# A change to a kernel

A Trainium2 kernel in Tile for eight cores. Each change is traced through the code before it is run; then its result is given, and at the end why.

## The inputs

From the reference program:

~~~python
D_MODEL = 1024
BATCH = 1
SEQ = 256
DEPTH = 1
GRID_W = 64
CTX_LEN = 256
HEAD_DIM = 64
RWKV_WIDTH = D_MODEL
RWKV_HEADS = RWKV_WIDTH // HEAD_DIM
DECAY_LORA = 64
ICLR_LORA = 64
GATE_LORA = 128
GN_EPS = 64e-5
NORM_EPS = 1e-12
CONV_WIDTH = D_MODEL
CONV_GROUPS = CONV_WIDTH // HEAD_DIM
CONV_K = 3
N_EXPERTS = 32
TOP_K = 4
D_FF = D_MODEL
SWIGLU_LIMIT = 7.0
SWIGLU_ALPHA = 1.702
MOE_BLOCK = 256
RMS_EPS = 1e-6
K_OFF = 0
V_OFF = K_OFF + RWKV_WIDTH
DECAY_OFF = V_OFF + RWKV_WIDTH
ICLR_OFF = DECAY_OFF + 2 * DECAY_LORA
STATE_COLS = ICLR_OFF + 2 * ICLR_LORA
R_OFF = STATE_COLS
GLORA_OFF = R_OFF + RWKV_WIDTH
SHIFT_COLS = GLORA_OFF + GATE_LORA
CONV_OFF = SHIFT_COLS
GATE_OFF = CONV_OFF + 3 * CONV_WIDTH
N_IN = GATE_OFF + 2 * D_MODEL
kernel_name = 'hybrid_rwkv7_shortconv_moe_diffusion_block'
~~~

The reference program's inputs, by name, type and shape, before any split over the cores:

~~~text
x: bfloat16 [1, 256, 1024]
c: bfloat16 [1, 1024]
ctx: bfloat16 [1, 256, 1024]
c_ctx: bfloat16 [1024]
w_ada: bfloat16 [1, 1024, 6144]
b_ada: bfloat16 [1, 6144]
norm_pre_mix: bfloat16 [1, 1024]
norm_post_mix: bfloat16 [1, 1024]
norm_pre_ffn: bfloat16 [1, 1024]
norm_post_ffn: bfloat16 [1, 1024]
w_in: bfloat16 [1, 1024, 8576]
mu_shift: bfloat16 [1, 3456]
w0: bfloat16 [1, 2, 1024]
w_decay_up: bfloat16 [1, 2, 64, 1024]
a0: bfloat16 [1, 2, 1024]
w_iclr_up: bfloat16 [1, 2, 64, 1024]
k_k: bfloat16 [1, 1024]
k_a: bfloat16 [1, 1024]
r_k: bfloat16 [1, 16, 64]
w_gate_up: bfloat16 [1, 128, 1024]
ln_x_w: bfloat16 [1, 1024]
ln_x_b: bfloat16 [1, 1024]
conv_w: bfloat16 [1, 3, 1024]
w_out: bfloat16 [1, 1024, 1024]
w_router: bfloat16 [1, 1024, 32]
b_router: bfloat16 [1, 32]
w_exp_in: bfloat16 [1, 32, 1024, 2048]
b_exp_in: bfloat16 [1, 32, 2048]
w_exp_out: bfloat16 [1, 32, 1024, 1024]
b_exp_out: bfloat16 [1, 32, 1024]
~~~

## The kernel

This version passes the check below. Parts that the changes do not touch are left out, as marked.

~~~python
import contextlib
import math
import numpy as np
import concourse.bass as bass
import concourse.tile as tile
from concourse import mybir
BF = mybir.dt.bfloat16
F16 = mybir.dt.float16
F32 = mybir.dt.float32
OP = mybir.AluOpType
AF = mybir.ActivationFunctionType
GROUPS = [list(range(8))]
CEXP = 0.5 * math.exp(-0.5)
LN16 = math.log(16.0)
LN32 = math.log(32.0)
NSLOT = 128
NPRE = 10
NPRE2 = 8
def input_shard_spec():
    a = ("core_a", "core_b", "hbm")
    return {
        "w_ada": (None, None, a), "b_ada": (None, a),
        "w_decay_up": (None, None, None, a), "w_iclr_up": (None, None, None, a),
        "w0": (None, None, a), "a0": (None, None, a),
        "k_k": (None, a), "k_a": (None, a), "r_k": (None, a, None),
        "w_gate_up": (None, None, a), "ln_x_w": (None, a), "ln_x_b": (None, a),
        "conv_w": (None, None, a), "w_out": (None, a, None),
        "w_exp_in": (None, a, None, None), "b_exp_in": (None, a, None),
        "w_exp_out": (None, a, None, None), "b_exp_out": (None, a, None),
    }
# ... lines 31 to 47 left out
def _sel_table():
    t = np.zeros((128, 8), np.float32)
    p = np.arange(128)
    for j in range(4):
        t[:, j] = p % 4 == j
    t[:, 4] = p % 2 == 0
    t[:, 5] = p % 2 == 1
    t[:, 6] = p < 64
    t[:, 7] = p >= 64
    return t
def kernel(tc, ins, outs):
    nc = tc.nc
    V, S, G, T, SY = nc.vector, nc.scalar, nc.gpsimd, nc.tensor, nc.sync
# ... lines 61 to 65 left out
    def cost(eng, o, fast=False):
        if not hasattr(o, "shape"):
            o = o.ap
        n = 1
        for v in o.shape[1:]:
            n *= v
        load[eng] += 0.04 + n * 0.00086 if eng == "S" else 0.06 + n * (0.0006 if fast else 0.00105)
    def tt(eng, o, a, b, op):
        if eng is V:
            cost("V", o, True)
        return eng.tensor_tensor(out=o, in0=a, in1=b, op=op)
    def ts(eng, o, a, s1, op0, s2=None, op1=None):
        if eng is V:
            cost("V", o, True)
        if op1 is None:
            return eng.tensor_scalar(out=o, in0=a, scalar1=s1, scalar2=None, op0=op0)
        return eng.tensor_scalar(out=o, in0=a, scalar1=s1, scalar2=s2, op0=op0, op1=op1)
    def stt(o, a, s, b, op0, op1):
        cost("V", o)
        return V.scalar_tensor_tensor(out=o, in0=a, scalar=s, in1=b, op0=op0, op1=op1)
    def act(o, i, f, **k):
        cost("S", o)
        return S.activation(o, i, f, **k)
    def mm(o, l, r, start=True, stop=True, **k):
        return T.matmul(o, l, r, start=start, stop=stop, **k)
    def evac(o, i, scale=None, eng=None):
        n = 1
        for v in o.shape[1:]:
            n *= v
        if eng == "S" or eng is None and load["S"] + n * 0.00086 <= load["V"] + n * 0.00105:
            cost("S", o)
            return S.activation(o, i, AF.Copy) if scale is None else act(o, i, AF.Copy, scale=scale)
        cost("V", o)
        return V.tensor_copy(o, i) if scale is None else V.tensor_scalar(out=o, in0=i, scalar1=scale, scalar2=None, op0=OP.mult)
    def after(a, b):
        tc.add_manual_dep(a.ins, b.ins.name, mybir.DependencyInfo(mybir.DependencyClass.NoSync, mybir.DependencyReason.DATA), reason="issue order")
    def rebalance():
        load["V"] = load["S"] = 0.0
    w1 = ins["w_exp_in"][0]
    w2 = ins["w_exp_out"][0]
    with tc.tile_pool(name="glob", bufs=1) as gp, tc.tile_pool(name="wexp", bufs=NPRE) as wp, contextlib.ExitStack() as octx:
        cst = gp.tile([128, 20, 128], F16, name="cst")
        ident = cst[:, C_ID, :]
        x2T = gp.tile([128, 8, 32], F32, name="x2T")
        g2n = gp.tile([128, 8], F32, name="g2n")
        h2all = gp.tile([128, 2, 1024], F16, name="h2all")
        gall = gp.tile([128, 2, 4], F32, name="gall")
        wchunks = {}
        def wsrc(e, part):
            if part < 4:
                fo = 1024 * (part % 2) + 512 * (part // 2)
                return w1[e, :, fo:fo + 512] if isinstance(e, int) else w1[e, :, fo:fo + 512].rearrange("o k f -> (o k) f")
            fo = 512 * (part - 4)
            return w2[e, :, fo:fo + 512] if isinstance(e, int) else w2[e, :, fo:fo + 512].rearrange("o k f -> (o k) f")
        def load_chunk(e, part, wp_=None):
            t = (wp_ or wp).tile([128, 8, 512], BF, name="wc", tag="wc")
            SY.dma_start(t[:], wsrc(e, part).rearrange("(k p) f -> p k f", p=128))
            wchunks[e, part] = t
        with contextlib.ExitStack() as mctx:
            mp = mctx.enter_context(tc.tile_pool(name="mix", bufs=1))
            pp = mctx.enter_context(tc.tile_pool(name="psm", bufs=8, space=bass.MemoryType.PSUM))
            mgc = tc.tile_pool(name="mixg", bufs=1, side="right")
            mgp = mgc.__enter__()
            mwc = tc.tile_pool(name="mixw", bufs=1)
            mw_ = mwc.__enter__()
            mac = tc.tile_pool(name="mixa", bufs=1)
            ma = mac.__enter__()
            def bank(dt=F32):
                return pp.tile([128, 512 if dt == F32 else 1024], dt, name="bk", tag="bk")
            prm = mp.tile([128, 128], BF, name="prm")
            rows = {}
            nrow = [0]
            def prow(key, ap, n, eng):
                rows[key] = nrow[0]
                eng.dma_start(prm[nrow[0]:nrow[0] + n, :], ap)
                nrow[0] += n
# ... lines 142 to 145 left out
            wada = ma.tile([128, 8, 768], BF, name="wada", tag="big")
            xt = ma.tile([128, 4, 1024], BF, name="xt")
            xo = mp.tile([32, 1024], BF, name="xo")
            sel = mp.tile([128, 8], F32, name="sel")
            def load_ada(q):
                SY.dma_start(wada[:, 4 * q:4 * q + 4, :],
                             ins["w_ada"][0, 512 * q:512 * q + 512, :].rearrange("(k p) f -> p k f", p=128))
# ... lines 153 to 158 left out
            CC = nrow[0]
# ... lines 160 to 173 left out
            CA = nrow[0]
            wz = {}
            wv = ins["w_in"][0].rearrange("(k p) f -> p k f", p=128)
            wdu = ma.tile([128, 128], BF, name="wdu")
            wiu = ma.tile([128, 128], BF, name="wiu")
            wgu = ma.tile([128, 128], BF, name="wgu")
            def load_z(nm):
                _, off, sh = [b for b in blocks if b[0] == nm][0]
                w = 256 if nm == "lwa" else 128
                t = wz[nm] if nm in wz else (mgp if nm in ("gc", "xin", "ga", "gbr", "gb") else ma).tile([128, 8, w], BF, name="wz_" + nm)
                SY.dma_start(t[:], wv[:, :, bass.ds(off + pid * 128, 128)] if sh else wv[:, :, off:off + w])
                wz[nm] = t
            load_z("k")
            idb = mp.tile([128, 128], BF, name="idb")
            V.tensor_copy(idb[:], ident)
            pc = mp.tile([128, 128], F32, name="pc")
            def col(key, k=0, n=1):
                return pc[:, rows[key] + k:rows[key] + k + n]
            def pcols(a, b):
                pt = bank(BF)
                T.transpose(pt[:, :b], prm[:b, :], idb[:b, :b])
                V.tensor_copy(pc[:, a:b], pt[:, a:b])
            pcols(0, CC)
            sil = ma.tile([128, 8, 2], F16, name="sil")
            tnh = ma.tile([128, 16], F32, name="tnh")
# ... lines 199 to 205 left out
            modm = ma.tile([128, 6, 2], F32, name="modm")
            ts(V, modm[:], psm[:, :12].rearrange("p (i s) -> p i s", s=2), 0.5, OP.mult)
            tt(V, modm[:], modm[:], col("bada", 0, 6).unsqueeze(2).to_broadcast([128, 6, 2]), OP.add)
            moda = gp.tile([128, 8, 12], F32, name="moda")
# ... lines 210 to 213 left out
            gate_t = ma.tile([128, 8, 256], BF, name="wz_lwa")
# ... lines 215 to 232 left out
            NR = nrow[0]
            for c in range(2):
                SY.dma_start(xo[16 * c:16 * c + 16, :], ins["x"][0, bass.ds(pid * 16 + 128 * c, 16), :])
            wo = mp.tile([128, 1024], BF, name="wo")
            SY.dma_start(wo[:], ins["w_out"][0])
            wr = mp.tile([128, 8, 32], BF, name="wr")
            G.dma_start(wr[:], ins["w_router"][0].rearrange("(k p) e -> p k e", p=128))
            br = mp.tile([1, 32], BF, name="br")
# ... lines 241 to 244 left out
            gs = mp.tile([128, 8, 2], F32, name="gs")
            for s_ in range(2):
                gs_inst = stt(gs[:, :, s_], mall[:, 8:16, s_], 1.0, col("npm", 0, 8), OP.add, OP.mult)
            nhalf = mp.tile([128, 8], F32, name="nhalf")
            V.memset(nhalf[:], -0.5)
            ss = mp.tile([128, 4], F32, name="ss")
            junk = ma.tile([128, 1024], F16, name="junk")
            rst = mp.tile([128, 4], F32, name="rst")
            dg = ma.tile([128, 4, 128], F16, name="dg")
            bx = ma.tile([128, 2, 6], F32, name="bx")
            ba = ma.tile([128, 2], F32, name="ba")
# ... lines 256 to 270 left out
            hTx = mgp.tile([128, 8, 256], F16, name="hTx")
            hTc = ma.tile([128, 8, 256], F16, name="hTc")
# ... lines 273 to 278 left out
            def zblock(nm, n, w0=0):
                ps = bank()
                sk = dict(skip_group_check=True)
                for k in range(8):
                    if n == 512:
                        mm(ps[:, :256], wz[nm][:, k, w0:w0 + 128], hTc[:, k, :], k == 0, False, **sk)
                    mm(ps[:, n - 256:n], wz[nm][:, k, w0:w0 + 128], hTx[:, k, :], k == 0 and n == 256, k == 7, **sk)
                return ps
            Dm = {}
            def shift_mats(nm, eng):
                n = 256 if nm in ("r", "lg") else 512
                D = ma.tile([128, 7, 128], F16, name="D_" + nm)
                msc = ma.tile([128, 7], F32, name="msc_" + nm)
# ... lines 292 to 303 left out
            def zraw(nm, n, w0=0, key=None):
                ps = zblock(nm, n, w0)
                z16 = ma.tile([128, 512], F16, name="z16", tag="z16", bufs=3)
                evac(z16[:, :n], ps[:, :n])
                return z16, n, key or nm
            def shift(zz):
                z16, n, nm = zz
                D = Dm[nm]
# ... lines 312 to 325 left out
            hw0 = mp.tile([128, 4], F32, name="hw0")
            ts(V, hw0[:, 0:2], col("w0", 0, 2), 0.5, OP.mult)
            ts(V, hw0[:, 2:4], col("a0", 0, 2), 0.5, OP.mult)
            cka = mp.tile([128, 1], F32, name="cka")
            ts(V, cka[:], col("k_a"), -1.0, OP.mult, 2.0, OP.add)
            bls = mp.tile([128, 2], F32, name="bls")
            V.memset(bls[:, 0:1], -LN16)
            V.memset(bls[:, 1:2], -LN32)
            b16 = mp.tile([128, 1], F32, name="b16")
            V.memset(b16[:], LN16)
            smask = ma.tile([128, 512], F32, name="smask")
# ... lines 337 to 339 left out
            for d in range(2):
                dl = ma.tile([128, 16], F32, name=f"dl{d}")
# ... lines 342 to 344 left out
            k16 = mw_.tile([128, 512], F16, name="k16")
            v16 = mw_.tile([128, 512], F16, name="v16")
            r16 = mw_.tile([128, 256], F16, name="r16")
            la16 = ma.tile([128, 512], F16, name="la16")
            tl16 = ma.tile([128, 512], F16, name="tl16")
            sg16 = ma.tile([128, 256], F16, name="sg16")
            sel2 = sel[:, 6:8]
            scr = ma.tile([128, 6, 512], F32, name="scr", tag="big")
            ep = mp.tile([128, 2, 16], F32, name="ep")
            At, Bt, Kt, Rt, kd2, ex, tas = [], [], [], [], [], [], []
            dcs = {}
            def decay_a(d):
# ... lines 357 to 361 left out
                C = scr[:, 2 + d, :]
# ... lines 363 to 365 left out
                mc = ma.tile([128, 16], F32, name=f"mc{d}")
                lc = ma.tile([128, 16], F32, name=f"lc{d}")
# ... lines 368 to 381 left out
            def decay_b(d):
                C, Dx = dcs[d]
                eA = ma.tile([128, 512], F16, name=f"eA{d}")
                eB = ma.tile([128, 512], F16, name=f"eB{d}")
                eR = ma.tile([128, 256], F16, name=f"eR{d}")
# ... lines 387 to 396 left out
            def iclr(d):
                pa = bank()
                mm(pa[:], wiu[64 * d:64 * d + 64, :], la16[64 * d:64 * d + 64, :])
                ta = ma.tile([128, 512], F16, name=f"ta{d}")
                act(ta[:], pa[:], AF.Tanh, scale=0.5, bias=hw0[:, 2 + d:3 + d])
                kd = mw_.tile([128, 512], F16, name=f"kd{d}")
                act(kd[:], ta[:], AF.Identity, scale=col("k_a"), bias=cka[:])
                tt(V, kd[:], kd[:], k16[:], OP.mult)
                tas.append(ta)
                kd2.append(kd)
# ... lines 407 to 414 left out
            ksq = ma.tile([128, 512], F32, name="ksq")
            act(ksq[:], psk[:], AF.Square, scale=col("k_k"))
            evac(k16[:], psk[:], eng="S")
            kq = ma.tile([128, 512], F16, name="kq")
# ... lines 419 to 424 left out
            kn = mw_.tile([128, 8], F32, name="kn")
# ... lines 426 to 435 left out
            kne = ma.tile([128, 8, 64], F16, name="kne")
# ... lines 437 to 440 left out
            kk16 = mw_.tile([128, 512], F16, name="kk16")
# ... lines 442 to 444 left out
            for d in range(2):
                eA, eB, eR = ex[d]
                at = mw_.tile([128, 512], F16, name=f"at{d}")
                bt = mw_.tile([128, 512], F16, name=f"bt{d}")
                kt = mw_.tile([128, 512], F16, name=f"kt{d}")
                rt = mw_.tile([128, 256], F16, name=f"rt{d}")
# ... lines 451 to 461 left out
            g1n = mp.tile([128, 8], F32, name="g1n")
            tt(V, g1n[:], mall[:, 16:24, 0], col("npo", 0, 8), OP.mult)
            gs2 = mp.tile([128, 8], F32, name="gs2")
# ... lines 465 to 470 left out
            gg = mw_.tile([128, 256], F16, name="gg")
            evac(gg[:], psg[:, :256], eng="S")
            for nm in ("gc", "xin", "gb", "ga", "gbr"):
                raw[nm] = mw_.tile([128, 256], F16, name="raw_" + nm)
            def gate_block(nm):
                psl = zblock(nm, 256)
                if nm in ("ga", "gbr"):
                    act(raw[nm][:], psl[:, :256], AF.Tanh, scale=0.5)
                else:
                    evac(raw[nm][:], psl[:, :256], eng="S")
            epsc = gp.tile([128, 2], F32, name="epsc")
            G.memset(epsc[:, 0:1], 1e-6)
            G.memset(epsc[:, 1:2], 64e-5 / 256)
            dum = gp.tile([128, 2], F32, name="dum")
# ... lines 485 to 491 left out
            cv = mw_.tile([128, 256], F16, name="cv")
            bvl = raw["ga"]
            rb = raw["xin"]
            rkc = mp.tile([128, 1], F32, name="rkc")
            def branch_a():
                u16 = raw["gc"]
                tt(V, u16[:], u16[:], raw["xin"][:], OP.mult)
                ts(V, cv[:], u16[:], col("conv", 1), OP.mult)
                stt(cv[:, 1:], u16[:, :255], col("conv", 0), cv[:, 1:], OP.mult, OP.add)
            def branch_b():
                u16 = raw["gc"]
                stt(cv[:, :255], u16[:, 1:], col("conv", 2), cv[:, :255], OP.mult, OP.add)
                tt(V, cv[:], raw["gb"][:], cv[:], OP.mult)
                stt(cv[:], raw["gbr"][:], 1.0, cv[:], OP.add, OP.mult)
            def branch_c():
                stt(gg[:], raw["ga"][:], 1.0, gg[:], OP.add, OP.mult)
                ts(V, rkc[:], col("r_k"), 0.25, OP.mult)
                tt(V, rb[:], kd2[0][:, 256:], kd2[1][:, 256:], OP.add)
                stt(rb[:], rb[:], rkc[:], r16[:], OP.mult, OP.mult)
            def branch_d():
                psb = bank()
                mm(psb[:, :256], cst[:, C_BLK, :], rb[:])
                tt(V, bvl[:], psb[:, :256], v16[:, 256:], OP.mult)
                stt(bvl[:], bvl[:], col("ln_x_b"), gg[:], OP.add, OP.mult)
                tt(V, cv[:], cv[:], bvl[:], OP.add)
                ts(V, gg[:], gg[:], col("ln_x_w"), OP.mult)
            mac.__exit__(None, None, None)
            mkc = tc.tile_pool(name="mixk", bufs=1, reuse_waits="tile")
            mk_ = mkc.__enter__()
            mbc = tc.tile_pool(name="mixb", bufs=1, reuse_waits="tile")
            mb_ = mbc.__enter__()
            RHS = mk_.tile([128, 2, 2, 4, 128], F16, name="RHS")
            Btok = mk_.tile([128, 2, 4, 128], F16, name="Btok")
            Ktok = mk_.tile([128, 2, 4, 128], F16, name="Ktok")
            Vtok = mk_.tile([128, 4, 128], F16, name="Vtok")
            def tok_v():
                pv = bank(F16)
                for i in range(4):
                    T.transpose(pv[:, 128 * i:128 * i + 128], v16[:, 128 * i:128 * i + 128], ident)
                evac(Vtok[:].rearrange("p i c -> p (i c)"), pv[:, :512], eng="S")
            def tok(d, which):
                src = (At, Bt, Kt)[which][d]
                pv = bank(F16)
                for i in range(4):
                    T.transpose(pv[:, 128 * i:128 * i + 128], src[:, 128 * i:128 * i + 128], ident)
                if which == 0:
                    evac(RHS[:, :, d, :, 0:64], pv[:, :512].rearrange("p (i h c) -> p h i c", i=4, h=2), eng="S")
                else:
                    evac((None, Btok, Ktok)[which][:, d, :, :].rearrange("p i c -> p (i c)"), pv[:, :512], eng="S")
            rebalance()
            nWZ = mk_.tile([128, 2, 2, 4, 128], F16, name="nWZ")
            PT = mk_.tile([128, 2, 2, 2, 128], F16, name="PT")
            QT = mk_.tile([128, 2, 2, 2, 128], F16, name="QT")
            GT = mk_.tile([128, 2, 2, 128], F16, name="GT")
            M16 = mk_.tile([128, 2, 16, 64], F16, name="M16")
            N16 = mk_.tile([128, 2, 16, 64], F16, name="N16")
            S0 = mk_.tile([128, 2, 16, 64], F16, name="S0")
            I4 = ident.unsqueeze(1).to_broadcast([128, 4, 128])
            sk = dict(skip_group_check=True)
            def cm(c0, flip=False):
                m_ = cst[:, c0 + 1:c0 - 1:-1, :] if flip else cst[:, c0:c0 + 2, :]
                return m_.unsqueeze(2).to_broadcast([128, 2, 2, 128])
            def masked(o, ps, c0, flip=False, eng=V):
                return tt(eng, o, ps, cm(c0, flip), OP.mult)
            def v4(ps):
                return ps[:].rearrange("p (d i c) -> p d i c", d=2, i=2)
            def qn(ap4):
                return ap4.rearrange("p d i c -> p (d i c)")
            def q4(t, q):
                return t[:, q // 2, q % 2, :]
            units = {}
            def tl4(nm, ph, h, bufs=1):
                return mb_.tile([128, 2, 2, 128], F16, name=f"{nm}{h}{ph}", tag=f"{nm}{h}{ph}", bufs=bufs)
            def unit_a(ph, h):
# ... lines 566 to 581 left out
                X = tl4("X", ph, h, 2)
                tt(G, X[:].rearrange("p d i c -> p (d i) c"), X1[:].rearrange("p d i c -> p (d i) c"), I4, OP.add)
                units.setdefault(ph, {})[h] = [Lm, X1, X, None, ofs]
            def unit_of(ph, h, lv):
                masked(units[ph][h][4][lv][:], units[ph][h][0][:], C_OFF + 2 + 2 * lv, eng=G)
            def unit_t(ph, h):
                u = units[ph][h]
                psT = bank(F16)
                for q in range(4):
                    T.transpose(psT[:, 128 * q:128 * q + 128], q4(u[1], q), ident)
                Y = tl4("Y", ph, h, 2)
                tt(V, Y[:].rearrange("p d i c -> p (d i) c"), psT[:, :512].rearrange("p (q c) -> p q c", q=4), I4, OP.add)
                u[3] = Y
            def unit_b(ph, h):
                hs = slice(64 * h, 64 * h + 64)
                psB = bank()
                for q in range(4):
                    d, ii = q // 2, q % 2
                    sl = slice(128 * (2 * ph + ii), 128 * (2 * ph + ii) + 128)
                    mm(psB[:, 128 * q:128 * q + 128], Kt[d][hs, sl], At[d][hs, sl])
                Bm = tl4("Bm", ph, h)
                masked(Bm[:], v4(psB), C_STR, flip=True)
                return Bm
            def unit_v(ph, h, Bm):
                hs = slice(64 * h, 64 * h + 64)
                psV = bank()
                for q in range(4):
                    mm(psV[:, 64 * q:64 * q + 64], q4(Bm, q), Vtok[:, 2 * ph + q % 2, hs])
                evac(RHS[:, h, :, 2 * ph:2 * ph + 2, 64:128], psV[:, :256].rearrange("p (d i c) -> p d i c", d=2, i=2))
            def level_e(ph, lv):
                for h in range(2):
                    u = units[ph][h]
                    psE = bank()
                    for q in range(4):
                        mm(psE[:, 128 * q:128 * q + 128], q4(u[4][lv], q), q4(u[3], q))
                    E = tl4("E", ph, h, 1)
                    tt(V, E[:].rearrange("p d i c -> p (d i) c"), psE[:].rearrange("p (q c) -> p q c", q=4), I4, OP.add)
                    u.append(E)
            def level_xy(ph, lv):
                for h in range(2):
                    u = units[ph][h]
                    E = u.pop()
                    X = u[2]
# ... lines 625 to 637 left out
            def apply_t(ph):
                for h in range(2):
                    Y = units[ph][h][3]
                    psW = bank()
                    for q in range(4):
                        mm(psW[:, 128 * q:128 * q + 128], q4(Y, q), RHS[:, h, q // 2, 2 * ph + q % 2, :])
                    evac(nWZ[:, h, :, 2 * ph:2 * ph + 2, :], psW[:].rearrange("p (d i c) -> p d i c", d=2, i=2), -1.0)
            def pq(h):
                hs = slice(64 * h, 64 * h + 64)
                psP, psQ = bank(), bank()
                for q in range(4):
                    d, ii = q // 2, q % 2
                    sl = slice(256 + 128 * ii, 384 + 128 * ii)
                    rs = slice(128 * ii, 128 * ii + 128)
                    mm(psP[:, 128 * q:128 * q + 128], Bt[d][hs, sl], Rt[d][hs, rs])
                    mm(psQ[:, 128 * q:128 * q + 128], Kt[d][hs, sl], Rt[d][hs, rs])
                masked(PT[:, h], v4(psP), C_INC)
                masked(QT[:, h], v4(psQ), C_INC)
# ... lines 656 to 670 left out
            def chain(step):
                for d in range(2):
# ... lines 673 to 683 left out
                    else:
                        act(S0[:, d, cn, :], pS[:, :64], AF.Copy, scale=ep[:, d, c:c + 1])
            def gt():
                psG = bank()
                for d in range(2):
                    mm(psG[:, 256 * d:256 * d + 256], ident, Rt[d][:], d == 0, False, **sk)
                for h in range(2):
                    hs = slice(64 * h, 64 * h + 64)
                    for q in range(4):
                        d, ii = q // 2, q % 2
                        mm(psG[hs, 128 * q:128 * q + 128], nWZ[:, h, d, 2 + ii, 0:64], PT[:, h, d, ii, :], False, True, **sk)
                evac(GT[:].rearrange("p d i c -> p (d i c)"), psG[:])
# ... lines 696 to 742 left out
            apply_t(1)
            mbc.__exit__(None, None, None)
            gate_block("gbr")
            mgc.__exit__(None, None, None)
            act(dum[:, 0:1], raw["gbr"][:, 0:1], AF.Abs_reciprocal_sqrt)
            wp2 = octx.enter_context(tc.tile_pool(name="wexp2", bufs=NPRE2, side="right", reuse_waits="tile"))
            for e, p_ in order[NPRE:NPRE + NPRE2]:
# ... lines 750 to 759 left out
            def y_intra(h, ii):
                hs = slice(64 * h, 64 * h + 64)
                for d in range(2):
                    mm(pyv[h][:, ii, :], QT[:, h, d, ii, :], Vtok[:, 2 + ii, hs], d == 0 and ii == 0, False, **sk)
                    mm(pyv[h][:, ii, :], PT[:, h, d, ii, :], nWZ[:, h, d, 2 + ii, 64:128], False, False, **sk)
            def y_state(step):
                for d in range(2):
                    c = orders[d][step] - 8
                    ii, j = c // 4, c % 4
                    for h in range(2):
                        hs = slice(64 * h, 64 * h + 64)
                        mm(pyv[h][32 * j:32 * j + 32, ii, :], GT[hs, d, ii, 32 * j:32 * j + 32], S0[hs, d, 8 + c, :],
                           False, step == 15 and d == 1, tile_position=(64 * h, 32 * j), **sk)
            fill = [gt, lambda: (y_intra(0, 0), y_intra(0, 1), branch_a()), lambda: (y_intra(1, 0), y_intra(1, 1), branch_b()), branch_c, branch_d]
            for step in range(8, 15):
                chain(step)
                if fill:
                    fill.pop(0)()
                else:
                    for s_ in ([8, 9, 10, 11, 12] if step == 13 else [step - 1]):
                        y_state(s_)
            y_state(14)
            y_state(15)
            bst = mk_.tile([128, 2, 2, 6], F32, name="bst")
            bag = mk_.tile([128, 2, 2, 2], F32, name="bag")
            rsd = mk_.tile([128, 2, 2], F32, name="rsd")
            yn = mk_.tile([128, 2, 128], F16, name="yn")
# ... lines 787 to 789 left out
            for ii in range(2):
                for h in range(2):
                    V.bn_aggr(bag[:, ii, h, :], bst[:, ii, h, :])
            act(rsd[:], bag[:, :, :, 1], AF.Abs_reciprocal_sqrt, bias=epsc[:, 1:2])
            for ii in range(2):
                for h in range(2):
                    ts(V, yn[:, ii, 64 * h:64 * h + 64], pyv[h][:, ii, :], bag[:, ii, h, 0:1], OP.subtract, rsd[:, ii, h:h + 1], OP.mult)
            pyt = bank(F16)
            for ii in range(2):
                T.transpose(pyt[:, 128 * ii:128 * ii + 128], yn[:, ii, :], ident)
            mg = mp.tile([128, 256], F16, name="mg")
            tt(V, mg[:], pyt[:, :256], gg[:], OP.mult)
            tt(V, mg[:], mg[:], cv[:], OP.add)
            mkc.__exit__(None, None, None)
            mwc.__exit__(None, None, None)
            md_ = mctx.enter_context(tc.tile_pool(name="mixc", bufs=1, reuse_waits="tile"))
            mo_ = octx.enter_context(tc.tile_pool(name="moei", bufs=1, side="right", reuse_waits="tile"))
            binT = mo_.tile([128, 4, 128], BF, name="binT")
            G.memset(binT[:], 0.0)
            SY.dma_start(binT[:16], ins["b_exp_in"][0].rearrange("e (r p) -> r e p", p=128))
            boT = mo_.tile([128, 4, 128], BF, name="boT")
            G.memset(boT[:], 0.0)
            SY.dma_start(boT[:8], ins["b_exp_out"][0].rearrange("e (r p) -> r e p", p=128))
            idb16 = mo_.tile([128, 16], BF, name="idb16")
            G.tensor_copy(idb16[:], cst[:, C_ID, :16])
            gsu = [mo_.tile([128, 3, 512], F16, name=f"gsu{i}") for i in range(2)]
            yTs = mo_.tile([128, 8, NSLOT], F16, name="yTs")
            for t_ in gsu + [yTs]:
                G.memset(t_[:], 0.0)
            mxs = md_.tile([128, 8, 8, 32], F16, name="mxs")
            mxr = md_.tile([128, 8, 256], F16, name="mxr")
# ... lines 821 to 829 left out
            xoT = md_.tile([128, 8, 32], F32, name="xoT")
# ... lines 831 to 834 left out
            def colrms(pool, pbank, src, nm):
                sq = pool.tile([128, 256], BF, name="sq" + nm)
                act(sq[:], src, AF.Square)
                p1 = pbank()
                for k in range(8):
                    mm(p1[:, :32], cst[:, C_ONE, :], sq[:, 32 * k:32 * k + 32], k == 0, k == 7)
                rc = pool.tile([128, 32], F32, name="rc" + nm)
                act(rc[:], p1[:, :32], AF.Abs_reciprocal_sqrt, scale=1.0 / 1024, bias=epsc[:, 0:1])
                return rc, rc[:].unsqueeze(1).to_broadcast([128, 8, 32])
            def kb(ap):
                return ap.unsqueeze(2).to_broadcast([128, 8, 32])
            pmx = bank()
            for r in range(8):
                mm(pmx[:, :256], ident, mxr[:, r, :], r == 0, r == 7)
            pmv = pmx[:, :256].rearrange("p (k t) -> p k t", k=8)
            _, rb1 = colrms(md_, bank, pmx[:, :256], "a")
            tt(V, x2T[:], pmv, kb(g1n[:]), OP.mult)
            tt(V, x2T[:], x2T[:], rb1, OP.mult)
            tt(V, x2T[:], x2T[:], xoT[:], OP.add)
            rc2, rb2 = colrms(md_, bank, x2T[:].rearrange("p k t -> p (k t)"), "b")
            h2T = md_.tile([128, 8, 32], F32, name="h2T")
            tt(V, h2T[:], x2T[:], kb(gs2[:]), OP.mult)
            tt(V, h2T[:], h2T[:], rb2, OP.mult)
            tt(V, h2T[:], h2T[:], kb(sh2), OP.add)
            h2h = md_.tile([128, 8, 32], F16, name="h2h")
            h2l = md_.tile([128, 8, 32], F16, name="h2l")
            V.tensor_copy(h2h[:], h2T[:])
            tt(V, h2l[:], h2T[:], h2h[:], OP.subtract)
            pl = bank()
            mm(pl[:32, :32], cst[0:1, C_ONE, :32], br[:], True, False)
            for k in range(8):
                mm(pl[:32, :32], h2h[:, k, :], wr[:, k, :], False, False)
            for k in range(8):
                mm(pl[:32, :32], h2l[:, k, :], wr[:, k, :], False, k == 7)
            ptk = bank(F16)
            for k in range(8):
                T.transpose(ptk[:32, 128 * k:128 * k + 128], h2h[:, k, :], ident)
            h2o = md_.tile([32, 1024], F16, name="h2o")
            act(h2o[:], ptk[:32, :], AF.Copy)
            act(dum[0:32, 1:2], h2o[:, 0:1], AF.Exp, scale=0.0)
            pwm = bank()
            for _ in range(14):
                mm(pwm[:], ident, cst[:, 0:4, :].rearrange("p a b -> p (a b)"))
            lg = md_.tile([32, 32], F32, name="lg")
            mx8 = md_.tile([32, 8], F32, name="mx8")
            gte = md_.tile([32, 32], F32, name="gte")
            msk = md_.tile([32, 32], F32, name="msk")
            gsm = md_.tile([32, 1], F32, name="gsm")
            V.tensor_copy(lg[:], pl[:32, :32])
            V.max(mx8[:], lg[:])
            ts(V, gte[:], lg[:], mx8[:, 0:1], OP.subtract)
            ts(V, msk[:], lg[:], mx8[:, 3:4], OP.is_ge)
            act(gte[:], gte[:], AF.Exp)
            act(dum[0:32, 0:1], gte[:, 0:1], AF.Sigmoid, scale=0.0)
            tt(V, gte[:], gte[:], msk[:], OP.mult)
            V.reduce_sum(gsm[:], gte[:], axis=mybir.AxisListType.X)
            V.reciprocal(gsm[:], gsm[:])
            ts(V, gte[:], gte[:], gsm[:], OP.mult)
            with tc.collective(replica_groups=GROUPS, shared_outs=[gall[:], h2all[:]], sems=2, stream="rt") as cc:
                for c in range(2):
                    cc.remote_dma_broadcast_einops(h2all[:, c, :], h2o[16 * c:16 * c + 16, :], remote_sem=cc.sems[1], repeat="R p f -> S (R p) f")
                for c in range(2):
                    cc.remote_dma_broadcast_einops(gall[:, c, :], gte[16 * c:16 * c + 16, :], remote_sem=cc.sems[0], rearrange="R p (S e) -> S (R p) e")
                cc.wait_inc(cc.sems[0], 32, acquire=[gall[:]])
                cc.wait_inc(cc.sems[1], 32, acquire=[h2all[:]])
        with tc.tile_pool(name="moe", bufs=1, reuse_waits="tile") as ep_, tc.tile_pool(name="pse", bufs=1, space=bass.MemoryType.PSUM) as pq:
            rebalance()
            def bank2(dt=F32):
                return pq.tile([128, 512 if dt == F32 else 1024], dt, name="bq", tag="bq", bufs=2)
            pxt = [pq.tile([128, 512], F32, name=f"pxt{i}") for i in range(2)]
            pgt = [pq.tile([128, 512], F32, name=f"pgt{i}") for i in range(4)]
            for e, p_ in order[NPRE + NPRE2:]:
                load_chunk(e, p_)
            msk4 = ep_.tile([128, 2, 4], F16, name="msk4")
            ts(V, msk4[:], gall[:], 0.0, OP.is_gt)
            pp_ = bank2()
            for c in range(2):
                mm(pp_[:, 8:12], cst[:, C_ONE, :], msk4[:, c, :], c == 0, c == 1)
            mm(pp_[:, 0:4], cst[:, C_TRI, :], msk4[:, 0, :])
            mm(pp_[:, 4:8], cst[:, C_TRI, :], msk4[:, 1, :], True, False)
            mm(pp_[:, 4:8], cst[:, C_ONE, :], msk4[:, 0, :], False, True)
            cnt = ep_.tile([1, 5], mybir.dt.int32, name="cnt")
            ts(V, cnt[:, 0:4], pp_[0:1, 8:12], float(NSLOT), OP.min, 1.0, OP.max)
            V.tensor_reduce(cnt[:, 4:5], pp_[0:1, 8:12], axis=mybir.AxisListType.X, op=OP.max)
            for _ in range(4):
                mm(pgt[0][:], ident, cst[:, 0:4, :].rearrange("p a b -> p (a b)"))
            ET = mybir.EngineType
            engs = [ET.PE, ET.DVE, ET.Activation, ET.SP, ET.Pool]
            loads, nreg = nc.values_load_multi_w_load_instructions(cnt[0:1, 0:5], engines=engs, min_val=0, max_val=256, skip_runtime_bounds_check_because="clamped to 1..128; the fifth is a count of 256 tokens")
            cmax = nreg[4]
            def shapes(e):
                one, slots, four = cregs[T]
                return T.move_shape([T.shape_register(3 * e + i) for i in range(3)],
                                    [[(one, nreg[e]), (one, one), (one, one), (one, one)],
                                     [(one, nreg[e]), (slots, four), (one, one), (one, one)],
                                     [(0, nreg[e]), (one, four), (one, one), (one, one)]])
            def shapes2(e):
                for q_ in (V, S):
                    one, slots, four = cregs[q_]
                    q_.move_shape([q_.shape_register(e)], [[(one, nreg[e]), (slots, four), (one, one), (one, one)]])
            shapes(0)
            def dv(q_, e, ap):
                return ap.rearrange("p (f s) -> p f s", f=4).shape_from_register(q_.shape_register(e))
            pos = ep_.tile([128, 2, 4], F32, name="pos")
            stt(pos[:].rearrange("p c e -> p (c e)"), pp_[:, :8], 1.0, msk4[:].rearrange("p c e -> p (c e)"), OP.add, OP.mult)
            ts(V, pos[:], pos[:], -1.0, OP.add)
            Sel = ep_.tile([128, 2, 4, NSLOT], BF, name="Sel")
            SelT = ep_.tile([128, 4, 256], F16, name="SelT")
            iota = cst[:, C_IOTA, :]
            def select(e, p_):
                for c in range(2):
                    i_ = ts(V, Sel[:, c, e, :], iota, p_(c), OP.is_equal)
                return i_
            def select_t(e):
                sg = ep_.tile([128, 2, NSLOT], F16, name="SelG", tag="SelG", bufs=2)
                pt_ = bank2(F16)
                for c in range(2):
                    ts(V, sg[:, c, :], iota, pos[:, c, e:e + 1], OP.is_equal, gall[:, c, e:e + 1], OP.mult)
                    T.transpose(pt_[:, 128 * c:128 * c + 128], sg[:, c, :], ident)
                evac(SelT[:, e, :], pt_[:, :256], eng="S")
            ye = ep_.tile([128, 4, 1024], F16, name="ye")
            xes = {}
            def gather(e):
                xe = ep_.tile([128, 8, NSLOT], BF, name="xe", tag="xe", bufs=2)
                sr = T.shape_register(3 * e)
                for hf in range(2):
                    for kk in range(4):
                        k = 4 * hf + kk
                        for c in range(2):
                            mm(pxt[hf][:, 128 * kk:128 * kk + 128].shape_from_register(sr), h2all[:, c, 128 * k:128 * k + 128], Sel[:, c, e, :].shape_from_register(sr), c == 0, c == 1, **sk)
                    q_, ov = (V, S)[hf], xe[:, 4 * hf:4 * hf + 4, :].rearrange("p k s -> p (k s)")
                    if hf == 0:
                        V.tensor_copy(dv(V, e, ov), dv(V, e, pxt[hf][:]))
                    else:
                        S.activation(dv(S, e, ov), dv(S, e, pxt[hf][:]), AF.Copy)
                xes[e] = xe
            acs = {}
            def gate_up(e, hf):
                xe = xes[e]
                if hf == 0:
                    acs[e] = ep_.tile([128, 8, NSLOT], BF, name="ac", tag="ac", bufs=2)
                s1, s2, s3 = (T.shape_register(3 * e + i) for i in range(3))
                g_, s_, u_ = (gsu[hf][:, i, :] for i in range(3))
                for w in range(2):
                    pg = pgt[2 * hf + w]
                    qt = 2 * w + hf
                    mm(pg[:].rearrange("p (f s) -> p f s", f=4).shape_from_register(s2), binT[:, e, :], idb16[:, 4 * qt:4 * qt + 4].unsqueeze(2).to_broadcast([128, 4, 128]).shape_from_register(s3), True, False, **sk)
                    for ff in range(4):
                        for k in range(8):
                            mm(pg[:, 128 * ff:128 * ff + 128].shape_from_register(s1), wchunks[e, 2 * hf + w][:, k, 128 * ff:128 * ff + 128], xe[:, k, :].shape_from_register(s1), False, k == 7, **sk)
                    if w == 0:
                        ts(V, dv(V, e, g_), dv(V, e, pg[:]), 7.0, OP.min)
                        S.activation(dv(S, e, s_), dv(S, e, g_), AF.Sigmoid, scale=1.702)
                    else:
                        ts(V, dv(V, e, u_), dv(V, e, pg[:]), 7.0, OP.min, -7.0, OP.max)
                        ts(V, dv(V, e, u_), dv(V, e, u_), 1.0, OP.add)
                tt(V, u_, u_, g_, OP.mult)
                tt(V, acs[e][:, 4 * hf:4 * hf + 4, :].rearrange("p k s -> p (k s)"), u_, s_, OP.mult)
            def down(e):
                sr = T.shape_register(3 * e)
                for n in range(2):
# ... lines 996 to 1003 left out
                    if n == 0:
                        V.tensor_copy(dv(V, e, ov), dv(V, e, py[:]))
                    else:
                        S.activation(dv(S, e, ov), dv(S, e, py[:]), AF.Copy)
            def down_t(e):
                for n in range(2):
                    pt_ = bank2(F16)
                    for dd in range(4):
                        T.transpose(pt_[:, 128 * dd:128 * dd + 128], yTs[:, 4 * n + dd, :], ident)
                    evac(ye[:, e, 512 * n:512 * n + 512], pt_[:, :512], eng="VS"[n])
            wp2_row = ep_.tile([1, 2048], BF, name="brow", tag="y4")
            borow = ep_.tile([1, 1024], BF, name="borow", tag="z2")
            after(loads[1], select(0, lambda c: pos[:, c, 0:1]))
            shapes2(0)
            gather(0)
# ... lines 1019 to 1023 left out
            def rest():
                wb = [p_.tile([128, 8, 512], BF, name="wc", tag="wc") for p_ in (wp, wp, wp, wp, wp2, wp2)]
                sc, sd = (wp2.tile([128, 4096], F16, name="wc", tag="wc") for _ in range(2))
                brow = wp2_row[:]
                with tc.For_i(0, 4, 1) as ei:
# ... lines 1029 to 1033 left out
                    pg2 = ep_.tile([128, 2, 2], F32, name="pg2")
# ... lines 1035 to 1037 left out
                    sg2 = sc[:, 256:512].rearrange("p (c s) -> p c s", c=2)
                    sT2, xe, ac = sc[:, 512:768], sc[:, 1024:2048].rearrange("p (k s) -> p k s", k=8), sd[:, 0:1024]
                    acT, y2 = sd[:, 1024:2048], sd[:, 2048:3072]
                    pt_ = bank2(F16)
                    for c in range(2):
                        ts(V, s2[:, c, :], iota, pg2[:, 0, c:c + 1], OP.is_equal)
                        ts(V, sg2[:, c, :], s2[:, c, :], pg2[:, 1, c:c + 1], OP.mult)
                        T.transpose(pt_[:, 128 * c:128 * c + 128], sg2[:, c, :], ident)
                    V.tensor_copy(sT2, pt_[:, :256])
                    for hf in range(2):
                        for kk in range(4):
                            for c in range(2):
                                mm(pxt[hf][:, 128 * kk:128 * kk + 128], h2all[:, c, 512 * hf + 128 * kk:512 * hf + 128 * kk + 128], s2[:, c, :], c == 0, c == 1)
                        V.tensor_copy(xe[:, 4 * hf:4 * hf + 4, :].rearrange("p k s -> p (k s)"), pxt[hf][:])
                    for hf in range(2):
                        for w in range(2):
                            fo = 1024 * w + 512 * hf
                            mm(pgt[2 * hf + w][:], cst[0:1, C_ONE, :], brow[:, fo:fo + 512], True, False)
                            for k in range(8):
                                mm(pgt[2 * hf + w][:], xe[:, k, :], wb[2 * hf + w][:, k, :], False, k == 7)
                        g_, u_ = sc[:, 2048:2560], sc[:, 2560:3072]
                        t_ = sc[:, 3072:3584]
                        ts(V, g_, pgt[2 * hf][:], 7.0, OP.min)
                        act(t_, g_, AF.Tanh, scale=0.851)
                        ts(V, u_, pgt[2 * hf + 1][:], 7.0, OP.min, -7.0, OP.max)
                        stt(u_, u_, 1.0, g_, OP.add, OP.mult)
                        stt(ac[:, 512 * hf:512 * hf + 512], t_, 1.0, u_, OP.add, OP.mult)
                    pt_ = bank2(F16)
                    for f in range(8):
                        T.transpose(pt_[:, 128 * f:128 * f + 128], ac[:, 128 * f:128 * f + 128], ident)
                    V.tensor_copy(acT, pt_[:])
                    for n in range(2):
                        py_ = bank2()
                        mm(py_[:], cst[0:1, C_ONE, :], borow[:, 512 * n:512 * n + 512], True, False)
                        for f in range(8):
                            mm(py_[:], acT[:, 128 * f:128 * f + 128], wb[4 + n][:, f, :], False, f == 7)
                        ts(V, y2[:, 512 * n:512 * n + 512], py_[:], 0.5, OP.mult)
                    for dp in range(4):
                        pf = bank2()
                        for dd in range(2):
                            dt = 2 * dp + dd
                            mm(pf[:, 256 * dd:256 * dd + 256], y2[:, 128 * dt:128 * dt + 128], sT2)
                        fv = fxs[:, :, 2 * dp:2 * dp + 2, :].rearrange("p s d (c q) -> p (d c) s q", c=2)
                        tt(V, fv, pf[:].rearrange("p (j s q) -> p j s q", j=4, s=8), fv, OP.add)
# ... lines 1082 to 1095 left out
            fxs = ep_.tile([128, 8, 8, 32], F16, name="fxs", tag="x4")
# ... lines 1097 to 1103 left out
            down_t(3)
            act(dum[0:32, 0:1], dum[0:32, 1:2], AF.Abs_reciprocal_sqrt)
            for dp in range(4):
                pf = pcm[dp]
# ... lines 1108 to 1113 left out
            fxr = ep_.tile([128, 8, 256], F16, name="fxr", tag="y4")
# ... lines 1115 to 1118 left out
            for r in range(8):
                mm(pmx[:, :256], ident, fxr[:, r, :], r == 0, r == 7)
            _, rb3 = colrms(ep_, bank2, pmx[:, :256], "c")
            fo_ = ep_.tile([128, 8, 32], F32, name="fo_")
            tt(V, fo_[:], pmx[:, :256].rearrange("p (k t) -> p k t", k=8), kb(g2n[:]), OP.mult)
            tt(V, fo_[:], fo_[:], rb3, OP.mult)
            ob = ep_.tile([128, 8, 32], BF, name="ob")
            tt(V, ob[:], fo_[:], x2T[:], OP.add)
            idb2 = ep_.tile([128, 128], BF, name="idb2")
            V.tensor_copy(idb2[:], ident)
            oo = ep_.tile([32, 1024], BF, name="oo", tag="z2")
            for hf in range(2):
                pt_ = bank2(BF)
                for k in range(4):
                    T.transpose(pt_[:32, 128 * k:128 * k + 128], ob[:, 4 * hf + k, :], idb2[:])
                evac(oo[:, 512 * hf:512 * hf + 512], pt_[:32, :512], eng="SV"[hf])
            oall = ep_.tile([128, 2, 1024], BF, name="oall", tag="x4")
            with tc.collective(replica_groups=GROUPS, shared_outs=[oall[:]], sems=1, stream="out") as cc:
# ... lines 1137 to 1141 left out
~~~

## The check

Each version is built for the chip and then run in the instruction-level simulator with its race detector on. The run must end, and the outputs must be finite and agree with the reference within bounds. A version can fail by a data race, a semaphore race, a deadlock, NaN or inf, wrong values, a read of memory that it has not written, or a refusal by the build. The simulator fills memory that was never written with NaN and refuses most reads of bytes that still belong to an earlier tile. Tile gives a tile its slot at its first write; tiles of one tag take their slots in the order in which the code first writes them, while other ready work may be reordered; a deadlock over slots is found when the kernel is built.

## Change 1, to the kernel above

~~~diff
--- before.py
+++ after.py
@@ -843,6 +843,14 @@
                 return rc, rc[:].unsqueeze(1).to_broadcast([128, 8, 32])
             def kb(ap):
                 return ap.unsqueeze(2).to_broadcast([128, 8, 32])
+            wide = cst[:, 0:4, :].rearrange("p a b -> p (a b)")
+            wr32 = md_.tile([128, 8, 32], F32, name="wr32")
+            V.tensor_copy(wr32[:], wr[:])
+            def warm(n, t_=None):
+                t_ = bank() if t_ is None else t_
+                for _ in range(n):
+                    mm(t_[:], ident, wide)
+            warm(10)
             pmx = bank()
             for r in range(8):
                 mm(pmx[:, :256], ident, mxr[:, r, :], r == 0, r == 7)
@@ -857,39 +865,29 @@
             tt(V, h2T[:], h2T[:], rb2, OP.mult)
             tt(V, h2T[:], h2T[:], kb(sh2), OP.add)
             h2h = md_.tile([128, 8, 32], F16, name="h2h")
-            h2l = md_.tile([128, 8, 32], F16, name="h2l")
-            V.tensor_copy(h2h[:], h2T[:])
-            tt(V, h2l[:], h2T[:], h2h[:], OP.subtract)
+            act(h2h[:], h2T[:], AF.Copy)
+            act(dum[0:32, 1:2], rc2[0:32, 0:1], AF.Exp, scale=0.0)
             pl = bank()
             mm(pl[:32, :32], cst[0:1, C_ONE, :32], br[:], True, False)
             for k in range(8):
-                mm(pl[:32, :32], h2h[:, k, :], wr[:, k, :], False, False)
-            for k in range(8):
-                mm(pl[:32, :32], h2l[:, k, :], wr[:, k, :], False, k == 7)
+                mm(pl[:32, :32], h2T[:, k, :], wr32[:, k, :], False, k == 7)
             ptk = bank(F16)
             for k in range(8):
                 T.transpose(ptk[:32, 128 * k:128 * k + 128], h2h[:, k, :], ident)
-            h2o = md_.tile([32, 1024], F16, name="h2o")
-            act(h2o[:], ptk[:32, :], AF.Copy)
-            act(dum[0:32, 1:2], h2o[:, 0:1], AF.Exp, scale=0.0)
-            pwm = bank()
-            for _ in range(14):
-                mm(pwm[:], ident, cst[:, 0:4, :].rearrange("p a b -> p (a b)"))
-            lg = md_.tile([32, 32], F32, name="lg")
+            warm(16)
             mx8 = md_.tile([32, 8], F32, name="mx8")
             gte = md_.tile([32, 32], F32, name="gte")
-            msk = md_.tile([32, 32], F32, name="msk")
             gsm = md_.tile([32, 1], F32, name="gsm")
-            V.tensor_copy(lg[:], pl[:32, :32])
-            V.max(mx8[:], lg[:])
-            ts(V, gte[:], lg[:], mx8[:, 0:1], OP.subtract)
-            ts(V, msk[:], lg[:], mx8[:, 3:4], OP.is_ge)
+            h2o = md_.tile([32, 1024], F16, name="h2o")
+            V.max(mx8[:], pl[:32, :32])
+            ts(V, gte[:], pl[:32, :32], mx8[:, 0:1], OP.subtract)
+            act(h2o[:, 0:512], ptk[:32, 0:512], AF.Copy)
             act(gte[:], gte[:], AF.Exp)
-            act(dum[0:32, 0:1], gte[:, 0:1], AF.Sigmoid, scale=0.0)
-            tt(V, gte[:], gte[:], msk[:], OP.mult)
+            act(dum[0:32, 0:1], gsm[:], AF.Sigmoid, scale=0.0)
+            V.tensor_copy(h2o[:, 512:], ptk[:32, 512:])
+            stt(gte[:], pl[:32, :32], mx8[:, 3:4], gte[:], OP.is_ge, OP.mult)
             V.reduce_sum(gsm[:], gte[:], axis=mybir.AxisListType.X)
-            V.reciprocal(gsm[:], gsm[:])
-            ts(V, gte[:], gte[:], gsm[:], OP.mult)
+            ts(V, gte[:], gte[:], gsm[:], OP.divide)
             with tc.collective(replica_groups=GROUPS, shared_outs=[gall[:], h2all[:]], sems=2, stream="rt") as cc:
                 for c in range(2):
                     cc.remote_dma_broadcast_einops(h2all[:, c, :], h2o[16 * c:16 * c + 16, :], remote_sem=cc.sems[1], repeat="R p f -> S (R p) f")
@@ -1058,10 +1056,10 @@
                         g_, u_ = sc[:, 2048:2560], sc[:, 2560:3072]
                         t_ = sc[:, 3072:3584]
                         ts(V, g_, pgt[2 * hf][:], 7.0, OP.min)
-                        act(t_, g_, AF.Tanh, scale=0.851)
+                        act(t_, g_, AF.Sigmoid, scale=1.702)
                         ts(V, u_, pgt[2 * hf + 1][:], 7.0, OP.min, -7.0, OP.max)
                         stt(u_, u_, 1.0, g_, OP.add, OP.mult)
-                        stt(ac[:, 512 * hf:512 * hf + 512], t_, 1.0, u_, OP.add, OP.mult)
+                        tt(V, ac[:, 512 * hf:512 * hf + 512], t_, u_, OP.mult)
                     pt_ = bank2(F16)
                     for f in range(8):
                         T.transpose(pt_[:, 128 * f:128 * f + 128], ac[:, 128 * f:128 * f + 128], ident)
@@ -1071,7 +1069,7 @@
                         mm(py_[:], cst[0:1, C_ONE, :], borow[:, 512 * n:512 * n + 512], True, False)
                         for f in range(8):
                             mm(py_[:], acT[:, 128 * f:128 * f + 128], wb[4 + n][:, f, :], False, f == 7)
-                        ts(V, y2[:, 512 * n:512 * n + 512], py_[:], 0.5, OP.mult)
+                        V.tensor_copy(y2[:, 512 * n:512 * n + 512], py_[:])
                     for dp in range(4):
                         pf = bank2()
                         for dd in range(2):
~~~

### Trace

Step 1. The hunks in order.
- Hunk 1, after `kb`: adds `wide` (a view of `cst[:, 0:4, :]`, 512 F16 columns), a new `md_` tile `wr32` [128, 8, 32] F32 copied from `wr`, a helper `warm` that takes a `bank()` (tag "bk", bufs=8) and writes it with n matmuls, and `warm(10)`.
- Hunk 2a: `h2l` goes; `h2h` is now cast on ScalarE. The Exp dummy moves earlier and reads `rc2[0:32, 0:1]`. The router product becomes one fp32 loop over `h2T` and `wr32` into `pl`.
- Hunk 2b: `pwm` becomes `warm(16)`. `lg` and `msk` go. `mx8`, `gte` and the mask read `pl` in PSUM. `h2o` is filled in two halves by two engines. The Sigmoid dummy reads `gsm[:]`. The reciprocal and multiply become a divide.
- Hunk 3, in `rest`: Tanh with factor 0.851 becomes Sigmoid with 1.702, and the `stt` becomes a `tt`.
- Hunk 4: `y2` is copied without 0.5.

Step 2. `warm` and its banks. `t_ = bank() if t_ is None else t_`, then `mm(t_[:], ident, wide)`. The output is [128, 512] F32, 2 KiB per partition, one bank. The operands are F16 from `cst`, 128 stationary columns and 512 moving columns. Each matmul has start=True, so every trip overwrites: trips 0, 5 and 9 do the same thing. Does a never-read bank hold its slot? Its last accessor is its last matmul, and the release depends only on accessors. `pmx`, the `p1` of each `colrms`, `pl` and `ptk` follow with their own slots among eight, and none of them needs `warm` to wait for a later reader. The removed `pwm` had the same life. Closed by `mm(t_[:], ident, wide)` being the only access.

Step 3. `wr32`. The writer is `V.tensor_copy(wr32[:], wr[:])`, SBUF BF to SBUF F32, all 8 x 32 elements. `wr` is filled by `G.dma_start(wr[:], ...)` far earlier, in pool `mp`, which closes only with `mctx`. So every byte read by `wr32[:, k, :]` for k = 0, 3 and 7 is written under that name. Growth in `md_` is 1 KiB less the 512 bytes of `h2l` and the small `lg` and `msk`; no sum is needed.

Step 4. The router product. `mm(pl[:32, :32], cst[0:1, C_ONE, :32], br[:], True, False)` opens the group. Then k = 0 adds with start False, and k = 7 adds with stop True. Is an fp32 pair legal? `h2T[:, k, :]` is [128, 32] F32 and `wr32[:, k, :]` is [128, 32] F32, so both operands agree in width, and the output is fp32 in one bank. The Bass notes say a matmul loads fp32 weights itself. The opening matmul touches the same 32 partitions and 32 columns as the later ones, so its cleared and set bits cover what the later ones add to. The value is the same as the split sum `h2h + h2l`, with less rounding. Does `h2T` exist whole? `tt(V, h2T[:], h2T[:], kb(sh2), OP.add)` is its last write. Closed.

Step 5. `act(h2h[:], h2T[:], AF.Copy)` writes all of `h2h` before the transposes read it. The Exp dummy reads `rc2[0:32, 0:1]`; `colrms` returns `rc`, written by `act(rc[:], p1[:, :32], ...)` over 128 partitions and 32 columns. The dummy writes `dum[0:32, 1:2]`, whose later reader is `act(dum[0:32, 0:1], dum[0:32, 1:2], AF.Abs_reciprocal_sqrt)`. With scale 0.0 the value is exp(0), finite. It is an ordered read of written bytes.

Step 6. `V.max(mx8[:], pl[:32, :32])` takes one PSUM input. `ts(V, gte[:], pl[:32, :32], mx8[:, 0:1], OP.subtract)` takes one PSUM tensor and an SBUF pointer scalar. `stt(gte[:], pl[:32, :32], mx8[:, 3:4], gte[:], OP.is_ge, OP.mult)` takes one PSUM tensor, a pointer scalar and one SBUF tensor. The Trainium skill's PSUM page allows at most one tensor input from PSUM for VectorE and does not count pointer scalars, so all three are within the rule. `gte` after Exp holds exp(l - max); the mask is 1 for the top four, since column 3 of `mx8` is the fourth maximum.

Step 7. `h2o`. ScalarE writes columns 0:512 from `ptk[:32, 0:512]` and VectorE writes 512:1024 from `ptk[:32, 512:]`. `ptk` is F16 with 1024 columns, one 2 KiB bank, so two engines read one bank and quadrant, which the same page calls a collision if simultaneous. The Tile notes say same-bank pairs of two engines within a tensor are serialised. Both halves together cover what `h2o[16 * c:16 * c + 16, :]` sends. The suspicion ends there.

Step 8. The Sigmoid dummy: `act(dum[0:32, 0:1], gsm[:], AF.Sigmoid, scale=0.0)`. Who writes `gsm` before this? `gsm = md_.tile([32, 1], F32, name="gsm")` is a fresh tile. Accesses in code order after it: `V.max(mx8...)`, `ts(... gte ...)`, `act(h2o[:, 0:512] ...)`, `act(gte ...)`, then this read of `gsm[:]`. The first write is `V.reduce_sum(gsm[:], gte[:], ...)`, three lines later, and the last access is the divide. In the previous version the dummy read `gte[:, 0:1]`, written one line above. Does scale 0.0 avoid the read? No: the operand is still streamed through scale * in, and zero times NaN is NaN.

Step 9. Could reordering put the reduce first? Dependencies follow code order: the dummy reads `gsm` and the reduce writes it afterwards, a write after a read, so the reduce is held behind the dummy. No earlier tile of that name supplies bytes either, since `gsm` is created once in `mixc`. A slot there is either never written or holds an earlier pool's bytes. On every schedule the ScalarE read meets memory without its tile's data.

Step 10. The divide: `ts(V, gte[:], gte[:], gsm[:], OP.divide)` has `gsm` as a [32, 1] pointer scalar, written just above. It equals multiplying by the reciprocal. The Trainium skill does not say whether this operator is legal in that slot, but it names an iterative divide among VectorE's ALU operations.

Step 11. Hunks 3 and 4. The old form gives (tanh(0.851g) + 1) * u, which is 2 * sigmoid(1.702g) * u, halved at `y2`. The new form gives sigmoid(1.702g) * u with no halving. Both agree after the down product. `borow` enters that product with weight `cst[0:1, C_ONE, :]`, and under the old form it was halved with the rest; how `borow` is filled is in the left-out lines of `rest`, so its scale stays unsettled, and likewise that of `brow`.

Step 12. Weighing. The bank use, fp32 product, PSUM reads and split `h2o` close. The read of `gsm[:]` before its only producer is certain on every schedule and precedes the expert part, so it ranks above the unsettled bias scale. The expected failure is a read of unwritten or stale bytes at the Sigmoid dummy; a refusal at build over a tile with no slot is the lesser possibility.

Verdict before the run: it reads memory that it has not written, or goes out of bounds (chance of passing: 4 in 100).

### Result

The version read memory that it had not written, or went out of bounds.

~~~text
concourse.bass_interp.WorkerFailure: Worker process crashed during simulation: 1 (exit code 1), 2 (exit code 1), 3 (exit code 1), 4 (exit code 1), 5 (exit code 1), 6 (exit code 1), 7 (exit code 1), 8 (exit code 1)
Worker 1 raised RuntimeError: Attempt to read data for sbuf tensor gsm_1999 (id: 252) accessed memory that's potentially conflicting with
- gg_706 (line 471, id: 120)
(The other workers' errors are in this exception's `raised`, and on stderr.)
~~~

## Trying a fix

Step 8 found it: the Sigmoid dummy reads `gsm[:]` before `V.reduce_sum` first writes it. The message's sbuf tensor `gsm_1999` (id 252) is that tile, and `gg_706` (id 120) is the closed `mixw` pool's `gg`, whose bytes still lie there. The dummy needs a written operand; `gte[:, 0:1]`, just written by the Exp, supplies one.

~~~diff
--- before.py
+++ after.py
@@ -884,5 +884,5 @@
             act(h2o[:, 0:512], ptk[:32, 0:512], AF.Copy)
             act(gte[:], gte[:], AF.Exp)
-            act(dum[0:32, 0:1], gsm[:], AF.Sigmoid, scale=0.0)
+            act(dum[0:32, 0:1], gte[:, 0:1], AF.Sigmoid, scale=0.0)
             V.tensor_copy(h2o[:, 512:], ptk[:32, 512:])
             stt(gte[:], pl[:32, :32], mx8[:, 3:4], gte[:], OP.is_ge, OP.mult)
~~~

`gte` is written whole by the subtract and the Exp, so the dummy reads finite bytes, and the masking `stt` waits for that read. No space is added. What stays open is what the first fault may have hidden: the divide with a pointer scalar, the fp32 router product, and in `rest` the scale of `borow` and `brow`, whose fill is left out. The one-line restore itself carries almost no risk. Chance of passing: 80 in 100.

The patched version stopped with an error in the simulator.

~~~text
concourse.bass_interp.WorkerFailure: Worker process crashed during simulation: 1 (exit code 1), 2 (exit code 1), 3 (exit code 1), 4 (exit code 1), 5 (exit code 1), 6 (exit code 1), 7 (exit code 1), 8 (exit code 1)
Worker 1 raised NotImplementedError: DVE TensorScalarPtr wait:S[DVE_88]>=207 out=[dt.float32@gte_1998_set:[[32, 32], [1, 32]]] in=[dt.float32@gte_1998_set:[[32, 32], [1, 32]], dt.float32@gsm_1999_set:[[1, 32], [1, 1]]] op0=AluOpType.divide reverse0=False op1=AluOpType.bypass reverse1=False apply_transpose=False is_tensor_scalar_addr=False is_scalar_tensor_tensor=False is_tensor_tensor_scan=False negate_second_output=False  update:S[DVE_88]++1 layer=timed_kernel: divide has no VectorE implementation on trn2 (neuron-cc rejects it); use GpSimd
(The other workers' errors are in this exception's `raised`, and on stderr.)
~~~

### A second try, on top of the first

The first try's cause was right and its fault is gone: the dummy's read of `gsm` is no longer there, and another fault that it hid shows. The message names a DVE TensorScalarPtr with output and first input `gte_1998` [32, 32], pointer operand `gsm_1999` [32, 1] and op0 divide, and says that divide has no VectorE implementation on trn2. That is `ts(V, gte[:], gte[:], gsm[:], OP.divide)`, which the change put in place of a reciprocal and a multiply. Step 10 had left its legality open. No other printed line uses `OP.divide`. The repair has to supply `gte` divided by its row sum with supported operations. GpSimd, which the message suggests, would also reach these SBUF tiles, but the `V.reciprocal` and `OP.mult` pair is the form in the passing version and keeps the work on VectorE.

~~~diff
--- before.py
+++ after.py
@@ -888,5 +888,6 @@
             stt(gte[:], pl[:32, :32], mx8[:, 3:4], gte[:], OP.is_ge, OP.mult)
             V.reduce_sum(gsm[:], gte[:], axis=mybir.AxisListType.X)
-            ts(V, gte[:], gte[:], gsm[:], OP.divide)
+            V.reciprocal(gsm[:], gsm[:])
+            ts(V, gte[:], gte[:], gsm[:], OP.mult)
             with tc.collective(replica_groups=GROUPS, shared_outs=[gall[:], h2all[:]], sems=2, stream="rt") as cc:
                 for c in range(2):
~~~

Both instructions ran in the passing version on the same shapes, and `gsm` is written by `V.reduce_sum` just before. The row sum is at least 1, since the largest logit contributes exp(0), so the reciprocal is finite. No tile is added. The earlier router instructions have now run in the simulator without an error; their values are not yet compared. What remains is that comparison, the later expert part, and the bias scale in `rest`, whose fill is left out. Chance of passing: 86 in 100.

The patched version passed the check.

The run confirms that the two faults were all that stopped the version; the patched version was not run on a chip. The patch cures both. It gives up the change's `gsm` operand and its divide, and keeps the rest. The masking `stt` again waits for the dummy's read of `gte`; a dummy on `mx8[:, 0:1]`, already written by `V.max`, would avoid that wait. No hunk was tested alone.

## Why change 1 failed

The rule for the first message comes from the stated check: the simulator refuses most reads of bytes that still belong to an earlier tile, and a tile owns its bytes only from its first write. Before the change the dummy's operand was `gte[:, 0:1]`, which the Exp had already written.

On a chip the dummy would process stale bytes. Its result lands in `dum[0:32, 0:1]`, which no printed line reads as a value; the later dummy reads column 1. The gates use the `gsm` that `reduce_sum` writes. By the printed code only the checker objects to this read (not run on a chip).

The second fault is of another kind. Its rule comes from the second message: VectorE on trn2 has no divide as the operator of such an instruction, and neuron-cc rejects it. Before the change `V.reciprocal` and a multiply gave the quotient without that operator.

The trace in hindsight. Step 8 decided the first fault by asking who writes `gsm` before the dummy, and step 9 closed reordering. Step 12's lesser possibility, a refusal at build, is settled: both crashes came during simulation, so this check's build had accepted the program, `OP.divide` included. Step 10 raised the right question about the divide, and the first try's run answered it: an iterative divide among the ALU operations does not make the operator available to this instruction. Step 12 left that open point out of its weighing. Step 11's doubt over `brow` was needless: `brow` enters before the activation, where neither hunk changes a scale. For `borow` the step could have said more. The fill in the left-out lines of `rest` has no hunk, so the same `borow` reached `y2` halved before the change and reaches it whole after it. The claim that both forms agree after the down product therefore holds for the product alone: with a nonzero `borow` the two versions give different sums, and both passed. Which scale is right, and whether the check's inputs depend on that loop, is not printed, so the pass does not settle it.

To carry over. When a dummy activation that preloads a table is given a new operand, check that the operand's tile is written earlier in code order: `scale=0.0` does not stop the instruction from reading a float tile such as the F32 `gsm`. When an operator is new to a kernel, settle whether its engine implements it in that instruction before calling the line equivalent.
